# A change to a kernel

A Trainium2 kernel in raw Bass. Each change is traced through the code before it is run; then its result is given, and at the end why.

## The inputs

From the reference program:

~~~python
D_MODEL = 1024
BATCH = 1
SEQ = 512
DEPTH = 1
HEAD_DIM = D_MODEL // 16
RET_HEADS = 8
NSA_HEADS = 8
NSA_KV_GROUPS = 2
HEADS_PER_GROUP = NSA_HEADS // NSA_KV_GROUPS
RET_WIDTH = RET_HEADS * HEAD_DIM
NSA_WIDTH = NSA_HEADS * HEAD_DIM
MIX_WIDTH = RET_WIDTH + NSA_WIDTH
KV_WIDTH = NSA_KV_GROUPS * HEAD_DIM
RET_CHUNK = 128
RET_ROPE_BASE = 10000.0
NSA_ROPE_BASE = 500000.0
ROPE_DIM = HEAD_DIM // 4
CMP_BLOCK = 32
CMP_STRIDE = 16
CMP_HIDDEN = 256
SLC_BLOCK = 64
SLC_TOPK = 16
WINDOW = 512
NSA_QBLK = 64
NEG = -1e30
BIG = 1e9
EPS = 1e-6
SPLITS = (RET_WIDTH, RET_WIDTH, RET_WIDTH, RET_WIDTH, NSA_WIDTH, 6 * KV_WIDTH, 3 * NSA_HEADS, NSA_WIDTH)
PROJ_WIDTH = sum(SPLITS)
MLA_HEADS = 8
QK_NOPE = 64
QK_ROPE = 32
QK_HEAD = QK_NOPE + QK_ROPE
V_HEAD = 64
Q_LORA = 256
KV_LORA = 128
ROPE_THETA = 10000.0
Q_BLOCK = 128
RWKV_HEADS = 8
RWKV_HEAD = 64
RWKV_DIM = RWKV_HEADS * RWKV_HEAD
DECAY_LORA = 64
AAA_LORA = 64
GATE_LORA = 128
GN_EPS = 64e-5
PEER_HEADS = 8
TOPK = 16
def setup_inputs(seed=0):
    out = dict(first_inputs(seed))
    for name, value in second_inputs(seed + 1).items():
        if name != "x":
            out[name + "_2"] = value
    return out
def setup_inputs(seed=0):
    import zlib
    import numpy as np
    out = dict(_drawn_inputs(seed))
    spreads = {}
    factors = {'g_post': 3.475,
     'cmp_pe_k': 8.0,
     'cmp_w1_k': 3.345,
     'cmp_w2_k': 3.394,
     'cmp_pe_v': 8.0,
     'norm_mix_2': 5.172,
     'q_a_norm_2': 64.0,
     'w_uq_2': 19.383,
     'kv_a_norm_2': 64.0,
     'q_norm_2': 64.0,
     'k_norm_2': 64.0,
     'w_decay_up_2': 64.0,
     'w_aaa_up_2': 3.54,
     'aaa_base_2': 5.076,
     'k_k_2': 64.0,
     'k_a_2': 7.406,
     'r_k_2': 4.053,
     'ln_x_w_2': 64.0,
     'ln_x_b_2': 200.0,
     'norm_ffn_2': 37.6,
     'w_ukv_2': 4.844,
     'w_o_mla_2': 4.837,
     'decay_base_2': 8.0,
     'w_query_2': 8.0,
     'sub_keys1_2': 8.0,
     'sub_keys2_2': 8.0,
     'expert_down_2': 8.0,
     'expert_up_2': 8.0}
    for name, (base, spread) in spreads.items():
        noise = np.random.default_rng([zlib.crc32(name.encode()), seed]).standard_normal(out[name].shape)
        drawn = base * np.exp(spread * noise) if base else spread * noise
        out[name] = __import__('jax').numpy.asarray(drawn.astype(out[name].dtype))
    for name, factor in factors.items():
        out[name] = (out[name] * factor).astype(out[name].dtype)
    return out
~~~

## The kernel

This version passes the check below. Parts that the changes do not touch are left out, as marked.

~~~python
from contextlib import ExitStack
from dataclasses import dataclass
import numpy as np
import concourse.bass as bass
from concourse import mybir
F32 = mybir.dt.float32
F32R = mybir.dt.float32r
BF16 = mybir.dt.bfloat16
I32 = mybir.dt.int32
U32 = mybir.dt.uint32
ALU = mybir.AluOpType
ACT = mybir.ActivationFunctionType
AXX = mybir.AxisListType.X
ADD, SUB, MUL, MAX, MIN, EQ, POW = (ALU.add, ALU.subtract, ALU.mult, ALU.max, ALU.min, ALU.is_equal, ALU.pow)
P = 128
NT = 4
D = 1024
NJ = 8
# ... lines 19 to 76 left out
    def then_inc(self, sem, n):
        return self
# ... lines 79 to 84 left out
    def up(self, *key):
        self.n += self.step
        self.values[key] = self.n
        return self.sem, self.step
# ... lines 89 to 92 left out
    def now(self):
        return (self, self.n)
# ... lines 95 to 100 left out
    def wait_ge(self, *values):
        for v in values:
            if v is None:
                continue
            s, n = v
            n = s.total if n is None else n
            if self.e is not None and self.seen.get(id(s), 0) < n:
                self.seen[id(s)] = n
                self.e.wait_ge(s.sem, n)
# ... lines 110 to 113 left out
class Slots:
    every = []
    def __init__(self, views, order=None, turns=None):
        self.views, self.order, self.turns, self.of, self.back = views, order, turns, {}, {}
        if order is not None:
            self.of = {k: i % len(views) for i, k in enumerate(order)}
            self.before = {k: order[i - len(views)] for i, k in enumerate(order) if i >= len(views)}
        Slots.every.append(self)
        self.reset()
    def reset(self):
        self.n, self.held, self.used = 0, {}, set()
    def take(self, *key, at=None):
        if self.order is not None:
            prev = self.before.get(key)
        else:
            if at is None:
                at = self.turns[self.n] if self.turns else self.n % len(self.views)
                self.n += 1
            assert key not in self.used, key
            self.used.add(key)
            self.of[key] = at
            prev = self.held.get(at)
            self.held[at] = key
        if prev is None:
            return ()
        return self.back.get(prev, ()) if Eng.counting else self.back[prev]
    def __call__(self, *key):
        return self.views[self.of.get(key, 0) if Eng.counting else self.of[key]]
    def give(self, key, *values):
        self.back[key] = values
class Space:
    def __init__(self, ap, base, size):
        self.ap, self.at, self.end = ap, base, base + size
    def get(self, *shape):
        n = int(np.prod(shape))
        assert self.at + n <= self.end, (self.at, n, self.end)
        v = self.ap[:, self.at:self.at + n]
        self.at += n
        if len(shape) == 1:
            return v
        names = "abcd"[:len(shape)]
        return v.rearrange(f"p ({' '.join(names)}) -> p {' '.join(names)}",
                           **{names[k]: shape[k] for k in range(len(shape))})
# ... lines 157 to 162 left out
def ts(E, out_, a, s1, s2, op0, op1=None):
    if not E.e:
        return SKIP
    return E.e.tensor_scalar(out_, a, s1, s2, op0, op1) if op1 is not None else E.e.tensor_scalar(out_, a, s1, None, op0)
# ... lines 167 to 170 left out
def act(E, out_, a, f, **kw):
    return E.e.activation(out_, a, f, **kw) if E.e else SKIP
def cps(E, out_, a):
    return E.e.activation(out_, a, ACT.Copy) if E.e else SKIP
# ... lines 175 to 180 left out
def mm(E, out_, l, r, start, stop):
    return E.e.matmul(out_, l, r, start=start, stop=stop) if E.e else SKIP
def dma(E, out_, in_):
    return E.e.dma_start(out_, in_) if E.e else SKIP
# ... lines 185 to 191 left out
    for _ in range(n):
        next(stream, None)
def drain(stream):
    for _ in stream:
# ... lines 196 to 205 left out
def build(nc, A, out):
    Sig.every.clear()
    Slots.every.clear()
    ctx = ExitStack()
    with ctx:
        T, V, S, G, Q = [Eng() for _ in range(5)]
# ... lines 212 to 216 left out
        def arrival(name):
            return Sig(ctx.enter_context(nc.semaphore(name)), 16)
# ... lines 219 to 227 left out
        NCST = sum(CST.values())
# ... lines 229 to 234 left out
        with nc.sbuf_tensor("low", [P, nlow], F32) as low, nc.sbuf_tensor("high", [P, nph], F32) as high:
# ... lines 236 to 239 left out
        root = Space(low[:, :], 0, nlow)
        cst = root.get(NCST)
        C = {}
        o = 0
        for k, n in CST.items():
            C[k] = cst[:, o:o + n]
            o += n
        ident = C["ident"]
        nhalf = C["nhalf"]
        identb = root.get(64).bitcast(BF16)
        cmaskb = root.get(64).bitcast(BF16)
        hT = root.get(NJ, 512)
        gt1_2 = root.get(D)
        gt2_2 = root.get(D)
        colm = root.get(64)
# ... lines 255 to 261 stand in the diff
        assert root.at == nlow
        hTl = rview(hT_at, NJ, 512)
        wlo = [rview(wslot_at + 4096 * i, 4096) for i in range(NW)]
        hTh = rview(hi_at, NJ, 512)
        whi = [rview(hi_at + 4096 * (i + 1), 4096) for i in range(2)]
        banks = [ctx.enter_context(nc.psum_tensor(f"ps{i}", [P, 512], F32))[:, :] for i in range(8)]
        ps, po = Slots(banks[0:6]), Slots(banks[6:8])
        def jn(ap, n=512):
            return ap[:, 0:NJ * n].rearrange("p (j n) -> p j n", j=NJ)
        def rows8(src):
            return src.rearrange("(j p) n -> p j n", p=P)
        def q_weights(key, *pairs, at=None):
            Q.wait_ge(*W.take(*key, at=at))
            k = W.of[key]
            for view, src in pairs:
                dma(Q, view(W.views[k]), src).then_inc(*dw[k].up(*key))
        def loaded(*key):
            return dw[W.of[key]](*key) if key in W.of else None
        def cosr(k):
            return trig[:, k, 0, :]
        def sinr(k):
            return trig[:, k, 1, :]
# ... lines 284 to 290 stand in the diff
        pos = phase.get(16)
        G1 = phase.get(D)
        tmp0 = phase.rest()
        xt0 = tmp0.get(NT, D)
        ang, kk_, rr_ = [tmp0.get(9, 32) for _ in range(3)]
        nsat = tmp0.get(5, 16)
# ... lines 297 to 302 stand in the diff
        MOD += [("row", "w_ada", 2, 0, half, G1) for half in range(2)]
        MOD += [("col", "w_ada_2", w, 1, half, base) for w, base in ((0, 16), (1, 24), (3, 32), (4, 40)) for half in range(2)]
        MOD += [("row", "w_ada_2", w, 1, half, dst) for w, dst in ((2, gt1_2), (5, gt2_2)) for half in range(2)]
# ... lines 306 to 320 stand in the diff
                    ts(V, acc, w[:, j, :], c, None, MUL).then_inc(*dvem.up("sum", m, j))
# ... lines 322 to 334 stand in the diff
                i = mm(T, b, ones, acc, True, True)
            i.then_inc(*pem.up("close", m))
            acc_of(m).give((m,), pem.now())
# ... lines 338 to 344 stand in the diff
                d_ = to[:, half * 512:half * 512 + 512]
                V.wait_ge(d_rows.end())
                tt(V, d_, b, d_, ADD).then_inc(*dvem.up("close", m))
            ps.give(("mod", m), dvem.now())
        def v_finish_cols(base, bcol, bat, gp, dve, key):
            sh, sc = colm[:, base:base + 8], colm[:, base + 8:base + 16]
            V.wait_ge(dvem.now(), d_cols.end())
            tt(V, sh, sh, bcol[:, bat:bat + 8], ADD).then_inc(*dve.up("sh", key))
            tt(V, sc, sc, bcol[:, bat + 8:bat + 16], ADD).then_inc(*dve.up("sc", key))
            V.wait_ge(dve("sc", key))
            stt(V, sc, sc, 1.0, gp, ADD, MUL).then_inc(*dve.up("cols", key))
        def s_norm(t, x, xh, ss, sa, sg, *ready):
            S.wait_ge(*ready)
            act(S, xh[:, t, :], x[:, t, :], ACT.Square, accum_out=ss[:, t:t + 1]).then_inc(*sa.up("sq", t))
            if t % 2 == 0:
                S.wait_ge(sg("rms", t), sa("sq", t))
                act(S, xh[:, t, :], x[:, t, :], ACT.Copy, scale=ss[:, 4 + t:5 + t]).then_inc(*sa.up("xh", t))
        def v_norm(t, x, xh, ss, sa, sv, sg):
            r = ss[:, 4 + t:5 + t]
            V.wait_ge(sa("sq", t))
            ts(V, r, ss[:, t:t + 1], 1.0 / D, 1e-6, MUL, ADD).then_inc(*sv.up("ms", t))
            if t % 2:
                V.wait_ge(sg("rms", t))
                ts(V, xh[:, t, :], x[:, t, :], r, None, MUL).then_inc(*sv.up("xh", t))
# ... lines 369 to 372 left out
        def pe_hT(xh, st, sp, sa, sv):
            T.wait_ge(*[(sv if t % 2 else sa)("xh", t) for t in range(NT)], d_cst.end())
            for j in range(NJ):
                T.wait_ge(*ps.take("hT", st, j))
                b = ps("hT", st, j)
                for t in range(NT):
                    i = tr(T, b[:, t * P:(t + 1) * P], xh[:, t, j * P:(j + 1) * P], ident)
                i.then_inc(*sp.up("hT", j))
        def s_hT(st, base, sp, sa, cols):
            for j in range(1, NJ, 2):
                S.wait_ge(sp("hT", j), cols)
                act(S, hT[:, j, :], ps("hT", st, j), ACT.Identity, scale=colm[:, base + 8 + j:base + 9 + j],
                    bias=colm[:, base + j:base + j + 1]).then_inc(*sa.up("hT", j))
                ps.give(("hT", st, j), sa.now())
        def v_hT(st, base, sp, sv, cols):
            for j in range(0, NJ, 2):
                V.wait_ge(sp("hT", j), cols)
                ts(V, hT[:, j, :], ps("hT", st, j), colm[:, base + 8 + j:base + 9 + j], colm[:, base + j:base + j + 1],
                   MUL, ADD).then_inc(*sv.up("hT", j))
                ps.give(("hT", st, j), sv.now())
        def sp_start():
            dma(Q, cst, A["cst"]).then_inc(*d_cst.up())
            for dst, src in ((ct[:, 0:8], "c"), (ct[:, 8:16], "c_2"), (b1c, "b_ada_c"), (gp1, "g_pre"),
                             (b2c, "b_ada_2_c"), (gp2, "norm_mix_2"), (gp3, "norm_ffn_2")):
                dma(Q, dst, A[src]).then_inc(*d_cols.up())
            dma(Q, posi[:, 0:9].bitcast(I32), A["pos"]).then_inc(*d_pos.up())
# ... lines 399 to 407 stand in the diff
            for w in range(2):
                S.wait_ge(dve0("angle", w))
# ... lines 410 to 416 stand in the diff
                g_norm(t, ss0, dve0, pool0)
            meet(G, "start")
        def dve_start():
            V.wait_ge(d_cst.end())
            cp(V, identb, ident).then_inc(*dve0.up("identb"))
            cp(V, cmaskb, C["caus"]).then_inc(*dve0.up("cmaskb"))
            V.wait_ge(act0("tanh"))
# ... lines 424 to 429 stand in the diff
            inv = C["inv"]
            tt(V, ang[:, 0:4, :], bx(pos[:, 0:4], 2, (P, 4, 32)), bx(inv[:, 0:32], 1, (P, 4, 32)), MUL).then_inc(*dve0.up())
            p4 = pos[:, 4:5]
            tt(V, ang[:, 4, 0:8], p4.to_broadcast([P, 8]), inv[:, 32:40], MUL).then_inc(*dve0.up())
            tt(V, ang[:, 4, 8:16], p4.to_broadcast([P, 8]), inv[:, 32:40], MUL).then_inc(*dve0.up())
            tt(V, ang[:, 4, 16:32], p4.to_broadcast([P, 16]), inv[:, 40:56], MUL).then_inc(*dve0.up())
            tt(V, ang[:, 5:9, 0:16], bx(pos[:, 5:9], 2, (P, 4, 16)), bx(inv[:, 40:56], 1, (P, 4, 16)), MUL).then_inc(*dve0.up())
            tt(V, ang[:, 5:9, 16:24], bx(pos[:, 0:4], 2, (P, 4, 8)), bx(inv[:, 32:40], 1, (P, 4, 8)), MUL).then_inc(*dve0.up())
            tt(V, ang[:, 5:9, 24:32], bx(pos[:, 0:4], 2, (P, 4, 8)), bx(inv[:, 32:40], 1, (P, 4, 8)), MUL).then_inc(*dve0.up())
            pi2 = 2 * np.pi
            m1 = 6.28125
# ... lines 441 to 443 left out
            for w, shift in ((0, 0.25), (1, 0.0)):
                if w:
                    V.wait_ge(act0("sin", 0))
                V.wait_ge(dve0.now())
                ts(V, kk_, ang, float(np.float32(1 / pi2)), shift, MUL, ADD).then_inc(*dve0.up())
                V.wait_ge(dve0.now())
                ts(V, kk_, kk_, big, None, ADD).then_inc(*dve0.up())
                V.wait_ge(dve0.now())
                ts(V, kk_, kk_, big, None, SUB).then_inc(*dve0.up())
                V.wait_ge(dve0.now())
                stt(V, rr_, kk_, -m1, ang, MUL, ADD).then_inc(*dve0.up())
                V.wait_ge(dve0.now())
                stt(V, rr_, kk_, -m2, rr_, MUL, ADD).then_inc(*dve0.up())
                V.wait_ge(dve0.now())
                stt(V, rr_, kk_, -m3, rr_, MUL, ADD).then_inc(*dve0.up())
                V.wait_ge(dve0.now())
                if shift:
                    ts(V, rr_, rr_, float(np.pi / 2), None, ADD).then_inc(*dve0.up())
                    V.wait_ge(dve0.now())
                lim = float(np.float32(3.1415925))
                ts(V, rr_, rr_, lim, -lim, MIN, MAX).then_inc(*dve0.up("angle", w))
            for t in range(NT):
# ... lines 466 to 479 stand in the diff
            PIECES[i], PIECES[i + 1] = PIECES[i + 1], PIECES[i]
        def pe_mod_side():
            for kind, m in PIECES:
                if kind == "c":
                    pe_mod_close(m)
                yield
        def dve_mod_side():
            for kind, m in PIECES:
                if kind == "a":
                    v_mod_sum(m, range(0, 4))
                elif kind == "b":
                    v_mod_sum(m, range(4, 8))
                else:
                    v_mod_close(m)
# ... lines 494 to 500 left out
        d_c1, d_cw = arrival("c1"), arrival("cmpw")
        ph = phase.rest()
        ph.end -= 1152
        c1 = ph.get(sum(C1.values()))
# ... lines 505 to 511 left out
        mix = ph.get(NT, D)
# ... lines 513 to 532 left out
        tmps = Slots([tmpb[:, i, :] for i in range(3)],
                     [(w, t) for w in ("rq", "rk", "sg1", "nq") for t in range(NT)] +
                     [(w, t) for t in range(NT) for w in ("ks", "kw")] + [("sg2", 0), ("sg2", 1), ("kc", 0), ("sg2", 2), ("sg2", 3)])
        rots = Slots([rotb[:, i, :] for i in range(2)], [(w, t) for w in ("rq", "nq") for t in range(NT)])
        PROJ1 = {"rq": (0, 512), "rk": (512, 512), "rv": (1024, 512), "sg1": (1536, 512), "nq": (2048, 512),
                 "kva": (2560, 512), "kvb": (3072, 280), "sg2": (3352, 512)}
        def tok(t):
            return slice(t * P, (t + 1) * P)
        def turned(key):
            return {"rq": rqT, "rk": rkT, "nq": nqT}[key]
        def pe_proj(w, t):
            n = PROJ1[w][1]
            T.wait_ge(loaded("p1", w), *ps.take(w, t))
            wv, b = jn(W("p1", w), n), ps(w, t)
            for j in range(NJ):
                i = mm(T, b[:, 0:n], hT[:, j, tok(t)], wv[:, j, :], j == 0, j == NJ - 1)
            i.then_inc(*pe1.up("proj", w, t))
            if t == NT - 1:
                W.give(("p1", w), pe1.now())
        def pe_turn(w, t, src, *ready):
            T.wait_ge(*ready, *ps.take("turn", w, t))
            b = ps("turn", w, t)
            for p in range(4):
                i = tr(T, b[:, p * P:(p + 1) * P], src[:, p * P:(p + 1) * P], ident)
            i.then_inc(*pe1.up("turn", w, t))
        def s_turn(w, t):
            S.wait_ge(pe1("turn", w, t))
            cps(S, turned(w)[:, :, tok(t)], v4(ps("turn", w, t))).then_inc(*act1.up("turn", w, t))
            ps.give(("turn", w, t), act1.now())
        def v_rope(w, t):
            s, u = halves(ps(w, t), H, 64), h3(tmps(w, t))
            dst = h3(rots("rq", t) if w == "rq" else rk[:, t, :])
            c_, s_ = bx(cosr(t), 1, (P, H, 32)), bx(sinr(t), 1, (P, H, 32))
            V.wait_ge(pe1("proj", w, t), act0("sin", 1), *tmps.take(w, t))
            if w == "rq":
                V.wait_ge(*rots.take("rq", t))
# ... lines 569 to 573 left out
        def g_rope(w, t):
            u = h3(tmps(w, t))
            dst = h3(rots("rq", t) if w == "rq" else rk[:, t, :])
# ... lines 577 to 580 left out
        def g_rope_part(sg, tm, key, x, n, half, cosa, sina, *ready, parts=P):
# ... lines 582 to 584 left out
            G.wait_ge(*ready, act0("sin", 1), *tm.take(*key))
# ... lines 586 to 593 left out
        def s_silu(w, t):
            S.wait_ge(pe1("proj", w, t), *tmps.take(w, t))
            act(S, tmps(w, t), ps(w, t), ACT.Tanh, scale=0.5).then_inc(*act1.up("tanh", w, t))
# ... lines 597 to 601 left out
        def pe_ret(t):
            for e in range(2):
                T.wait_ge(act1("turn", "rq", t), act1("turn", "rk", t), *ps.take("rs", t, e))
                rows, b = slice(64 * e, 64 * e + 64), ps("rs", t, e)
# ... lines 606 to 625 left out
        def v_ret(t):
# ... lines 627 to 660 left out
            ts(V, st[:, 0:8], st[:, 0:8], -1.0 / 64, None, MUL).then_inc(*dve1.up())
# ... lines 662 to 666 left out
            ts(V, st[:, 8:16], st[:, 8:16], 4.0 / 64, 4e-5, MUL, ADD).then_inc(*dve1.up("ms", t))
# ... lines 668 to 699 left out
        def s_kv(t):
# ... lines 701 to 704 left out
            for kind in range(3):
                src = a[:, kind * 128:(kind + 1) * 128].rearrange("p (g d) -> p g d", g=2)
                cps(S, kv_kind(kind), bx(src, 2, (P, 2, 2, 64))).then_inc(*act1.up())
            cps(S, vs[:, 0, t, :], a[:, 384:512]).then_inc(*act1.up())
            ps.give(("kva", t), act1.now())
            S.wait_ge(pe1("proj", "kvb", t))
            src = b[:, 0:128].rearrange("p (g d) -> p g d", g=2)
            cps(S, kv_kind(3), bx(src, 2, (P, 2, 2, 64))).then_inc(*act1.up())
            cps(S, vs[:, 1, t, :], b[:, 128:256]).then_inc(*act1.up())
            act(S, gl[:, t, :], b[:, 256:280], ACT.Tanh, scale=0.5).then_inc(*act1.up("kv", t))
            ps.give(("kvb", t), act1.now())
            S.wait_ge(pe1("kvT", t, 1))
            cps(S, KT[:, :, :, tok(t)], ps("kvT", t, 1).rearrange("p (x g t) -> p x g t", x=2, g=2)).then_inc(*act1.up("KT", t))
# ... lines 718 to 729 left out
        def pe_mix1():
            for w in ("rq", "rk"):
                for t in range(NT):
                    pe_proj(w, t)
                    yield
                    for x in ([t - 1] if t else []) + ([t] if t == NT - 1 else []):
                        src = rots("rq", x) if w == "rq" else rk[:, x, :]
                        pe_turn(w, x, src, pool1("rope", w, x))
                        if w == "rq":
                            rots.give(("rq", x), pe1.now())
# ... lines 740 to 759 left out
        def dve_mix1():
            for w in ("rq", "rk"):
# ... lines 762 to 780 left out
        def act_mix1():
            for w in ("rq", "rk"):
                for t in range(NT):
                    s_turn(w, t)
            for t in range(NT):
                S.wait_ge(pe1("proj", "rv", t))
                cps(S, rv[:, t, :], ps("rv", t)).then_inc(*act1.up("rv", t))
# ... lines 788 to 790 left out
            for t in range(NT):
                S.wait_ge(pe1("proj", "nq", t), *rots.take("nq", t))
                act(S, rots("nq", t), ps("nq", t), ACT.Copy, scale=0.125).then_inc(*act1.up("nq", t))
# ... lines 794 to 800 left out
        def pool_mix1():
# ... lines 802 to 804 left out
            dma(G, w2s[:, 0], rows8(A["cmp_w2_k"])).then_inc(*d_cw.up())
            dma(G, w2s[:, 1], rows8(A["cmp_w2_v"])).then_inc(*d_cw.up())
# ... lines 807 to 809 left out
            for w in ("rq", "rk"):
# ... lines 811 to 816 left out
            for t in range(NT):
                g_kv(t)
            G.wait_ge(act1("kv", NT - 1))
            ts(G, gl, gl, 1.0, None, ADD).then_inc(*pool1.up("gl"))
            meet(G, "mix1")
        def q_compress(x):
            q_weights(("cmp", x), (lambda s: s.rearrange("p (m n) -> p m n", m=16),
                                   A[("cmp_w1_k", "cmp_w1_v")[x]].rearrange("(m p) n -> p m n", p=P)))
        def sp_mix1():
            for names in (("rq",), ("rk",), ("rv",), ("sg1",), ("nq",), ("kva", "kvb"), ("sg2",)):
                if names == ("sg2",):
                    q_compress(0)
# ... lines 829 to 834 stand in the diff
        d_g1b, d_xt, d_xs1 = arrival("g1b"), arrival("xt"), arrival("xs1")
        a1 = retsp
        fl = a1.get(2048)
        flat = [fl[:, x * 1024:x * 1024 + 1024].rearrange("p (m g n) -> p m g n", m=16, g=2) for x in range(2)]
        hid = a1.get(2, 256)
        hidT = a1.get(2, 2, 64)
        hv4 = a1.get(2, 2, 4, 32)
        kcs = a1.get(2, 64)
        kcT = a1.get(64)
        vcbd = a1.get(2, 4, 64)
        ht_ = a1.get(2, 256)
        ring_a = [(a1.get(512), a1.get(512)) for _ in range(3)]
# ... lines 847 to 851 left out
        G1b = kc2[0].rearrange("p a b -> p (a b)")[:, 0:D]
        xt = a1.get(NT, D)
        def pe_compress():
            for x in range(2):
                w = W("cmp", x).rearrange("p (m n) -> p m n", m=16)
                T.wait_ge(loaded("cmp", x), dve2("flat", x), *ps.take("hid", x))
# ... lines 858 to 860 left out
                W.give(("cmp", x), pe2.now())
# ... lines 862 to 880 left out
        def v_compress():
            V.wait_ge(d_cw.end())
            for x in range(2):
                for g in range(2):
                    for aa in range(2):
                        src = kc2[x][:, g, 1 + 16 * aa:1 + 16 * aa + 512].rearrange(
                            "p (n b two) -> p b n two", n=32, b=8, two=2)[:, :, :, 0]
                        tt(V, flat[x][:, 8 * aa:8 * aa + 8, g, :], src,
# ... lines 889 to 912 left out
        def s_compress():
            for x in range(2):
                S.wait_ge(pe2("hid", x))
                act(S, ht_[0:64, x, :], ps("hid", x)[0:64, 0:256], ACT.Tanh, scale=0.5).then_inc(*act2.up("tanh", x))
            s_silu("sg2", 1)
            S.wait_ge(pe2("cmp", 0))
            act(S, kcs[0:64], bx(ps("cmp", 0)[0:64, 0:64], 1, (64, 2, 64)), ACT.Copy, scale=0.5).then_inc(*act2.up("kcs"))
            ps.give(("cmp", 0), act2.now())
            s_silu("sg2", 2)
        class Attn:
# ... lines 923 to 928 left out
                b = ps("S", self.sp, i)
# ... lines 930 to 938 left out
            def pe_product(self, i):
                it = self.items[i]
                T.wait_ge((self.sa if i % 2 else self.sv)("PT", i))
                if it.h == 0:
                    T.wait_ge(*po.take(self.sp, *it.bank))
                o_ = po(self.sp, *it.bank)[:, it.h * 64:it.h * 64 + 64]
# ... lines 945 to 947 left out
            def v_feed(self, i):
# ... lines 949 to 951 left out
                red(V, it.nmx, ps("S", self.sp, i)[:, 0:n], MAX, negate=True).then_inc(*self.sv.up("max", i))
                if it.scale != 1.0:
                    V.wait_ge(self.sv("max", i))
                    ts(V, it.nmx, it.nmx, it.scale, None, MUL).then_inc(*self.sv.up("max", i))
            def s_feed(self, i):
# ... lines 957 to 961 left out
                act(S, self.ring[i % 3][0][:, 0:n], ps("S", self.sp, i)[:, 0:n], ACT.Exp, bias=it.nmx, scale=it.scale,
                    accum_out=it.sum).then_inc(*self.sa.up("exp", i))
                ps.give(("S", self.sp, i), self.sa.now())
            def back(self, E, i):
# ... lines 966 to 971 left out
                (cps if E is S else cp)(E, self.ring[i % 3][1][:, 0:n], ps("PT", self.sp, i)[:, 0:n]).then_inc(*sig.up("PT", i))
# ... lines 973 to 1005 left out
        class Head:
# ... lines 1007 to 1013 left out
            sum: object
            nmx: object
            scale: float
            ready: object
        nsa_items = []
        for t in range(NT):
            for kind in range(2):
                for h in range(H):
                    rows, g, sv_ = slice(64 * (h % 2), 64 * (h % 2) + 64), h // 4, sm[:, t % 2, :]
# ... lines 1023 to 1138 left out
        def pool_nsa():
# ... lines 1140 to 1142 left out
            dma(G, G1b, A["g_post"].partition_broadcast(P)).then_inc(*d_g1b.up())
# ... lines 1144 to 1160 left out
        def into_hT(E, st, sp, sig, *ready):
            for j in range(1 if E is V else 0, NJ, 2):
                E.wait_ge(sp("into", j), *ready)
                (cps if E is S else cp)(E, hT[:, j, :], ps("into", st, j)).then_inc(*sig.up("into", j))
                ps.give(("into", st, j), sig.now())
        def pe_out1():
            pe_into_hT(mix, 1, pe3, *[pool2("mixed", t) for t in range(NT)])
            T.wait_ge(act3("into", 6), dve3("into", 7))
            for t in range(NT):
                for n in range(2):
                    T.wait_ge(loaded("out1", n), *ps.take("out1", t, n))
# ... lines 1172 to 1179 left out
        def dve_out1():
            V.wait_ge(dvem.now(), d_g1b.end())
            tt(V, G1, G1, G1b, MUL).then_inc(*dve3.up("G1"))
# ... lines 1183 to 1185 left out
            for t in range(NT):
                for n in range(2):
                    cs = slice(n * 512, n * 512 + 512)
                    V.wait_ge(act3("osq", t, n), dve3("G1"))
                    tt(V, y2[:, t, cs], ps("out1", t, n), G1[:, cs], MUL).then_inc(*dve3.up("y2", t, n))
# ... lines 1191 to 1194 left out
                ts(V, m, m, 1.0 / D, 1e-6, MUL, ADD).then_inc(*dve3.up("oms", t))
# ... lines 1196 to 1249 left out
        def pe_ps_side():
            for i, (blk, c0, n, t) in enumerate(JOBS):
                T.wait_ge(loaded("ps", blk), *ps.take("ps", i))
                w = jn(W("ps", blk), n)
                for j in range(NJ):
                    x = mm(T, ps("ps", i)[:, 0:n], hT[:, j, tok(t)], w[:, j, :], j == 0, j == NJ - 1)
# ... lines 1256 to 1259 left out
        def act_ps_side():
            for i, (blk, c0, n, t) in enumerate(JOBS):
# ... lines 1262 to 1264 left out
                cps(S, pst[:, i % 2, 0:n], ps("ps", i)[:, 0:n]).then_inc(*act4.up("ps", i))
# ... lines 1266 to 1282 left out
        def v_omla(it):
# ... lines 1284 to 1289 left out
            tt(V, h3(omla[:, t, :]), halves(po(pe4, t), H, 64), bx(mst[:, t, 48:56], 2, (P, H, 64)), MUL).then_inc(*dve4.up("omla", t))
# ... lines 1291 to 1298 left out
        def pe_mla():
            T.wait_ge(loaded("lat"))
# ... lines 1301 to 1317 left out
            for t in range(NT):
                for n in range(2):
                    T.wait_ge(dve4("lT", 2), loaded("ukv"), *ps.take("q", t, n))
# ... lines 1321 to 1338 left out
        def act_mla():
            S.wait_ge(d_xs1.end())
            for t in range(NT):
                S.wait_ge(pe4("lat", t))
                cps(S, lat[:, t, :], ps("lat", t)[:, 0:416]).then_inc(*act4.up("lat", t))
# ... lines 1344 to 1352 left out
            for t in range(NT):
                if t >= 2:
                    S.wait_ge(pe4("mT", t - 2, 1, 1))
                for n in range(2):
                    S.wait_ge(pe4("q", t, n))
                    cps(S, qk[:, t % 2, 0, 4 * n:4 * n + 4, :], halves(ps("q", t, n), 4, 96)).then_inc(*act4.up("q", t))
# ... lines 1359 to 1365 left out
                for which, dst in ((0, mqT), (1, mkT)):
                    for n in range(2):
                        S.wait_ge(pe4("mT", t, which, n))
                        cps(S, dst[0:96, 4 * n:4 * n + 4, tok(t)], halves(ps("mT", t, which, n), 4, P, 96)).then_inc(*act4.up("mT", t, which, n))
                        ps.give(("mT", t, which, n), act4.now())
        def dve_mla():
            V.wait_ge(act4("lsq"))
            ts(V, mst[:, :, 0:1], mst[:, :, 0:1], 1.0 / 256, 1e-6, MUL, ADD).then_inc(*dve4.up())
            ts(V, mst[:, :, 1:2], mst[:, :, 1:2], 1.0 / 128, 1e-6, MUL, ADD).then_inc(*dve4.up())
            ts(V, mst[:, :, 2:3], mst[:, :, 2:3], 1.0 / 32, 1e-6, MUL, ADD).then_inc(*dve4.up("lms"))
            V.wait_ge(pool4("lrms"), d_nrm.end())
            for t in range(NT):
                ts(V, lat[:, t, 0:256], lat[:, t, 0:256], mst[:, t, 0:1], None, MUL).then_inc(*dve4.up())
                ts(V, lat[:, t, 256:384], lat[:, t, 256:384], mst[:, t, 1:2], None, MUL).then_inc(*dve4.up())
# ... lines 1380 to 1382 left out
            for j in range(3):
                V.wait_ge(pe4("lT", j))
                ts(V, lT[:, j, :], ps("lT", j), qan[:, j:j + 1], None, MUL).then_inc(*dve4.up("lT", j))
                ps.give(("lT", j), dve4.now())
            yield
            for t in range(NT):
# ... lines 1389 to 1404 left out
                ts(V, ms[:, 0:16], ms[:, 0:16], 1.0 / 64, 1e-6, MUL, ADD).then_inc(*dve4.up())
                ts(V, ms[:, 16:24], ms[:, 16:24], 1.0 / 32, 1e-6, MUL, ADD).then_inc(*dve4.up("ms", t))
# ... lines 1407 to 1418 left out
        def pool_mla():
            G.wait_ge(d_xs1.end())
            dma(G, nrm[:, 0, :], A["q_norm_2"].partition_broadcast(P)).then_inc(*d_nrm.up())
            dma(G, nrm[:, 1, :], A["k_norm_2"].partition_broadcast(P)).then_inc(*d_nrm.up())
# ... lines 1423 to 1511 left out
        def sp_rows():
# ... lines 1513 to 1515 left out
            for (nm, n), view in zip(ROWS, row_of):
                dma(Q, view, A[nm].partition_broadcast(P)).then_inc(*d_row.up())
# ... lines 1518 to 1540 left out
        def s_low(t):
# ... lines 1542 to 1544 left out
            act(S, pr[:, 1664:1792], pr[:, 1664:1792], ACT.Tanh, scale=0.5).then_inc(*act5.up("low", t))
        def v_low(t):
            gd = prs[t % 2][:, 1664:1792]
            V.wait_ge(act5("low", t))
            ts(V, gd, gd, 0.5, 0.5, MUL, ADD).then_inc(*dve5.up("low", t))
# ... lines 1550 to 1561 left out
        def pe_up(t):
            T.wait_ge(dve5("loT", t), loaded("up"))
            for x in range(3):
                T.wait_ge(*ps.take("up", t, x))
            mm(T, ps("up", t, 0), loT[0:64, 0], wup[0:64, 0:512], True, True).then_inc(*pe5.up())
            mm(T, ps("up", t, 1), loT[64:128, 0], wup[64:128, 0:512], True, True).then_inc(*pe5.up())
            mm(T, ps("up", t, 2), loT[:, 1], wup[:, 512:1024], True, True).then_inc(*pe5.up("up", t))
        def v_up(t):
            V.wait_ge(pe5("up", t), d_row.end())
            tt(V, L, ps("up", t, 0), dbase, ADD).then_inc(*dve5.up())
            ps.give(("up", t, 0), dve5.now())
            tt(V, a_, ps("up", t, 1), abase, ADD).then_inc(*dve5.up("up", t))
            ps.give(("up", t, 1), dve5.now())
        def s_up(t):
# ... lines 1576 to 1578 left out
            cps(S, gs[t % 2], ps("up", t, 2)).then_inc(*act5.up("g", t))
            ps.give(("up", t, 2), act5.now())
            S.wait_ge(dve5("up", t))
            act(S, L, L, ACT.Tanh, scale=0.5).then_inc(*act5.up())
            act(S, a_, a_, ACT.Tanh, scale=0.5).then_inc(*act5.up("up", t))
        def v_key(t):
# ... lines 1585 to 1587 left out
            ts(V, L, L, -0.5 * EM05, -0.5 * EM05, MUL, ADD).then_inc(*dve5.up("L", t))
            ts(V, a_, a_, 0.5, 0.5, MUL, ADD).then_inc(*dve5.up())
# ... lines 1590 to 1593 left out
            ts(V, rs, rs, 1e-24, None, MAX).then_inc(*dve5.up("kkms", t))
# ... lines 1595 to 1602 left out
        def v_mean(t):
# ... lines 1604 to 1607 left out
            ts(V, rs[:, 16:24], rs[:, 16:24], -1.0 / 64, None, MUL).then_inc(*dve5.up())
# ... lines 1609 to 1616 left out
        def v_var(t):
# ... lines 1618 to 1621 left out
            ts(V, rs[:, 24:32], rs[:, 24:32], 1.0 / 64, 64e-5, MUL, ADD).then_inc(*dve5.up("yms", t))
# ... lines 1623 to 1678 left out
        def pe_gates():
            for n in range(4):
                w = jn(W.views[GATE_SLOT[n % 2]])
                for t in range(NT):
                    T.wait_ge(loaded("gate", n), *po.take("gate", n, t))
# ... lines 1684 to 1691 left out
        def act_gates():
            for n in range(4):
                for t in range(NT):
# ... lines 1695 to 1700 left out
                    act(S, wup[:, 1024 + 512 * k:1536 + 512 * k], po("gate", n, t), ACT.Tanh, scale=0.5).then_inc(*actg.up(n, t))
                    po.give(("gate", n, t), actg.now())
                    yield
        def sp_gates():
            for n in range(4):
                Q.wait_ge(*W.take("gate", n, at=GATE_SLOT[n % 2]))
                dma(Q, jn(W.views[GATE_SLOT[n % 2]]), rows8(A["w_in_2"][:, 2208 + n * 512:2720 + n * 512])).then_inc(
# ... lines 1708 to 1725 left out
        def pe_rwkv():
# ... lines 1727 to 1735 left out
            for t in range(NT):
# ... lines 1737 to 1760 left out
                                    i = mm(T, ps("mm", t, half_, e)[CH[c], o:o + 128].rearrange("p (a b) -> p a b", a=2),
                                           BK[CH[e], p, kind, CH[c]], X1[CH[e], p, :, CH[c]], True, True)
# ... lines 1763 to 1814 left out
                for c in range(2):
# ... lines 1816 to 1823 left out
                    if c == 0:
                        T.wait_ge(*po.take("y", t))
# ... lines 1826 to 1889 left out
                           halves(ps("mm", t, half_, e), 2, 256), mk, MUL).then_inc(*dve5.up("mm", t, half_, e))
# ... lines 1891 to 1931 left out
        def act_rwkv():
# ... lines 1933 to 1940 left out
            for t in range(NT):
# ... lines 1942 to 1946 left out
                act(S, e1, ps("cum", t), ACT.Exp, scale=-1.0).then_inc(*act5.up("e1n", t))
# ... lines 1948 to 1953 left out
                for n, dst in ((0, X1[:, :, 0]), (2, BK[:, :, 0])):
                    S.wait_ge(pe5("x", t, n))
                    cps(S, dst, v4(ps("x", t, n))).then_inc(*act5.up("x", t, n))
                    ps.give(("x", t, n), act5.now())
                step(gates, 4)
                for l in range(1, 6):
                    for e in range(2):
                        step(gates)
                        S.wait_ge(pe5("t1", t, l, e))
                        cps(S, T1b[e], v64(ps("t1", t, l, e))).then_inc(*act5.up("t1", t, l, e))
# ... lines 1964 to 1968 left out
                cps(S, BV, ps("bv", t)).then_inc(*act5.up("bv", t))
# ... lines 1970 to 1973 left out
                cps(S, U, ps("u", t)).then_inc(*act5.up("u", t))
# ... lines 1975 to 1977 left out
                for c in range(2):
                    cps(S, WT[:, c], v64(ps("wt", t, c))).then_inc(*act5.up("wt", t))
# ... lines 1980 to 1987 left out
                cps(S, y_, po("y", t)).then_inc(*act5.up("y", t))
# ... lines 1989 to 2051 left out
        STREAM = [rows8(A[nm]) for nm in ("w_o_mla_2", "w_o_rwkv_2")]
# ... lines 2053 to 2069 left out
        def q_block(i):
            src = STREAM[i]
# ... lines 2072 to 2122 left out
        def pe_split_into(w):
            src = omla if w == 0 else orr
# ... lines 2125 to 2594 left out
        def turns():
# ... lines 2596 to 2726 left out
        for _ in range(2):
# ... lines 2728 to 2787 left out
    A = {}
    for name, (shape, dt) in shapes.items():
        A[name] = nc.dram_tensor("in_" + name, shape, dt, kind="ExternalInput").ap()
    for name, shape in (("xs", (512, D)), ("ps", (513, RW)), ("orw", (512, 512)), ("gd", (16, P, P, 32)), ("gt", (2, P, NT, D)), ("au", (NE_, P, 2048))):
        A[name] = nc.dram_tensor("scratch_" + name, shape, F32, kind="Internal").ap()
# ... lines 2793 to 2802 left out
~~~

## The check

Each version is built for the chip and then run in the instruction-level simulator with its race detector on. The run must end, and the outputs must be finite and agree with the reference within bounds. A version can fail by a data race, a semaphore race, a deadlock, NaN or inf, wrong values, a read of memory that it has not written, or a refusal by the build. The simulator fills memory that was never written with NaN and refuses most reads of bytes that still belong to an earlier tile.

## Change 1, to the kernel above

~~~diff
--- before.py
+++ after.py
@@ -255,7 +255,7 @@
         ccol = root.get(16)
         trig = root.get(9, 2, 32)
         NW = 3
-        W = Slots([root.get(4096) for _ in range(NW)], turns=[int(k) for k in "012012021012102101222201212120120120"])
+        W = Slots([root.get(4096) for _ in range(NW)], turns=[int(k) for k in "10212021012102101222201212120120120"])
         dw = [arrival(f"w{i}") for i in range(NW)]
         phase = Space(high[:, :], 0, nph)
         whole = phase.rest()
@@ -284,7 +284,7 @@
         d_cst, d_cols, d_pos, d_x, d_rows = [arrival(n) for n in ("cst", "cols", "pos", "x", "rows")]
         pe0, dve0, act0, pool0 = four("start")
         pem, dvem = steps(T, "pe_mod"), steps(V, "dve_mod")
-        ct = phase.get(32)
+        ct, cch = phase.get(32), phase.get(8)
         gcols = phase.get(24 + 8 + 48 + 8 + 8)
         b1c, gp1, b2c, gp2, gp3 = (gcols[:, 0:24], gcols[:, 24:32], gcols[:, 32:80], gcols[:, 80:88], gcols[:, 88:96])
         posi = phase.get(16)
@@ -297,6 +297,8 @@
         xh0 = tmp0.get(NT, D)
         ss0 = tmp0.get(16)
         accs0 = Slots([tmp0.get(512) for _ in range(2)])
+        ada3 = tmp0.get(4096)
+        d_ada3 = arrival("ada3")
         end = Space(high[:, :], nph - 1152, 1152)
         ones, accs1 = end.get(P), Slots([end.get(512) for _ in range(2)])
         MOD = [("col", "w_ada", w, 0, half, 8 * w) for w in range(2) for half in range(2)]
@@ -306,15 +308,31 @@
         NMOD = len(MOD)
         def acc_of(m):
             return accs0 if m < 4 else accs1
+        PE_BLOCKS = (1, 1, 2, 2)
+        def mod_weights(m):
+            return (ada3, d_ada3(3)) if m == 3 else (W("ada", m), loaded("ada", m))
+        def blocks_of(m):
+            return 4 - PE_BLOCKS[m] if m < 4 else 4
         def q_mod(m):
             _, src, w, _, half, _ = MOD[m]
             c = w * D + half * 512
-            q_weights(("ada", m), (jn, rows8(A[src][:, c:c + 512])))
+            if m == 3:
+                dma(Q, jn(ada3), rows8(A[src][:, c:c + 512])).then_inc(*d_ada3.up(3))
+            else:
+                q_weights(("ada", m), (jn, rows8(A[src][:, c:c + 512])))
+        def pe_mod_blocks(m):
+            w, arrived = mod_weights(m)
+            T.wait_ge(arrived, dve0("cch"), *ps.take("mod", m))
+            for n in range(blocks_of(m), 4):
+                for j in range(NJ):
+                    i = mm(T, ps("mod", m)[:, n:n + 1], jn(w)[:, j, n * P:(n + 1) * P], cch[:, j:j + 1], j == 0, j == NJ - 1)
+            i.then_inc(*pem.up("blocks", m))
         def v_mod_sum(m, js):
             cc = MOD[m][3]
             if js[0] == 0:
-                V.wait_ge(loaded("ada", m), dve0("cc"), *acc_of(m).take(m))
-            w, acc = jn(W("ada", m)), acc_of(m)(m)
+                V.wait_ge(mod_weights(m)[1], dve0("cc"), *acc_of(m).take(m))
+            c = slice(0, blocks_of(m) * P)
+            w, acc = jn(mod_weights(m)[0])[:, :, c], acc_of(m)(m)[:, c]
             for j in js:
                 c = ccol[:, cc * 8 + j:cc * 8 + j + 1]
                 if j == 0:
@@ -322,13 +340,15 @@
                 else:
                     V.wait_ge(dvem("sum", m, j - 1))
                     stt(V, acc, w[:, j, :], c, acc, MUL, ADD).then_inc(*dvem.up("sum", m, j))
-            if js[-1] == NJ - 1:
-                W.give(("ada", m), dvem.now())
+            if js[-1] == NJ - 1 and m != 3:
+                W.give(("ada", m), dvem.now(), pem("blocks", m) if m < 4 else None)
         def pe_mod_close(m):
-            T.wait_ge(dvem("sum", m, NJ - 1), *ps.take("mod", m))
+            T.wait_ge(dvem("sum", m, NJ - 1))
+            if m >= 4:
+                T.wait_ge(*ps.take("mod", m))
             acc, b = acc_of(m)(m), ps("mod", m)
             if MOD[m][0] == "col":
-                for n in range(4):
+                for n in range(blocks_of(m)):
                     i = mm(T, b[:, n:n + 1], acc[:, n * P:(n + 1) * P], nhalf[:, 0:1], True, True)
             else:
                 T.wait_ge(pool1("ones"))
@@ -338,7 +358,7 @@
         def v_mod_close(m):
             kind, _, _, _, half, to = MOD[m]
             b = ps("mod", m)
-            V.wait_ge(pem("close", m))
+            V.wait_ge(pem("close", m), pem("blocks", m) if m < 4 else None)
             if kind == "col":
                 ts(V, colm[:, to + 4 * half:to + 4 * half + 4], b[:, 0:4], -2.0, None, MUL).then_inc(*dvem.up("close", m))
             else:
@@ -399,9 +419,6 @@
             dma(Q, xt0, A["x"].rearrange("(t p) d -> p t d", p=P)).then_inc(*d_x.up())
             for m in range(4):
                 q_mod(m)
-            dma(Q, G1, A["b_ada_r"][2 * D:3 * D].partition_broadcast(P)).then_inc(*d_rows.up())
-            dma(Q, gt1_2, A["b_ada_2_r"][2 * D:3 * D].partition_broadcast(P)).then_inc(*d_rows.up())
-            dma(Q, gt2_2, A["b_ada_2_r"][5 * D:6 * D].partition_broadcast(P)).then_inc(*d_rows.up())
         def act_start():
             S.wait_ge(d_cols.end())
             act(S, ct[:, 16:32], ct[:, 0:16], ACT.Tanh, scale=0.5).then_inc(*act0.up("tanh"))
@@ -410,7 +427,14 @@
                 act(S, trig[:, :, w, :], rr_, ACT.Sin).then_inc(*act0.up("sin", w))
             for t in range(NT):
                 s_norm(t, xt0, xh0, ss0, act0, pool0, d_x.end())
-            s_hT(0, 0, pe0, act0, dve0("cols", 0))
+            for j in range(NJ):
+                S.wait_ge(pe0("hT", j))
+                cps(S, hT[:, j, :], ps("hT", 0, j)).then_inc(*act0.up("raw", j))
+                ps.give(("hT", 0, j), act0.now())
+            for j in range(1, NJ, 2):
+                S.wait_ge(dve0("cols", 0), act0("raw", j))
+                act(S, hT[:, j, :], hT[:, j, :], ACT.Identity, scale=colm[:, 8 + j:9 + j],
+                    bias=colm[:, j:j + 1]).then_inc(*act0.up("hT", j))
             meet(S, "start")
         def pool_start():
             for t in range(NT):
@@ -424,6 +448,8 @@
             stt(V, ccol, ct[:, 16:32], 1.0, ct[:, 0:16], ADD, MUL).then_inc(*dve0.up("cc2"))
             V.wait_ge(dve0("cc2"))
             ts(V, ccol, ccol, 0.5, None, MUL).then_inc(*dve0.up("cc"))
+            V.wait_ge(dve0("cc"))
+            ts(V, cch, ccol[:, 0:8], -0.5, None, MUL).then_inc(*dve0.up("cch"))
             V.wait_ge(d_pos.end())
             cp(V, pos[:, 0:9], posi[:, 0:9].bitcast(I32)).then_inc(*dve0.up("pos"))
             V.wait_ge(dve0("pos"))
@@ -466,14 +492,21 @@
                 v_norm(t, xt0, xh0, ss0, act0, dve0, pool0)
             for m in range(4):
                 v_mod_sum(m, range(NJ))
-                v_mod_close(m)
+                if m:
+                    v_mod_close(m - 1)
+            v_mod_close(3)
             v_finish_cols(0, b1c, 0, gp1, dve0, 0)
-            v_hT(0, 0, pe0, dve0, dve0("cols", 0))
+            for j in range(0, NJ, 2):
+                V.wait_ge(act0("raw", j), dve0("cols", 0))
+                ts(V, hT[:, j, :], hT[:, j, :], colm[:, 8 + j:9 + j], colm[:, j:j + 1], MUL, ADD).then_inc(*dve0.up("hT", j))
             meet(V, "start")
         def pe_start():
+            pe_mod_blocks(0)
+            pe_hT(xh0, 0, pe0, act0, dve0)
             for m in range(4):
+                if m:
+                    pe_mod_blocks(m)
                 pe_mod_close(m)
-            pe_hT(xh0, 0, pe0, act0, dve0)
             meet(T, "start")
         PIECES = [(kind, m) for m in range(4, NMOD) for kind in ("a", "b", "c")]
         for i in range(2, len(PIECES) - 1, 3):
@@ -829,6 +862,9 @@
                 for w in names:
                     c, n = PROJ1[w]
                     q_weights(("p1", w), (lambda s, n=n: jn(s, n), rows8(A["w_in"][:, c:c + n])))
+                if names == ("rq",):
+                    for row, src, at in ((G1, "b_ada_r", 2), (gt1_2, "b_ada_2_r", 2), (gt2_2, "b_ada_2_r", 5)):
+                        dma(Q, row, A[src][at * D:at * D + D].partition_broadcast(P)).then_inc(*d_rows.up())
                 for _ in range(1 if names == ("sg2",) else NT * len(names)):
                     yield
         pe2, dve2, act2, pool2 = four("nsa")
~~~

### Trace

1. The hunks in order.
 - `W` turns string: a new 35-character string replaces the 36-character one.
 - `cch = phase.get(8)` added in the high region.
 - `ada3 = tmp0.get(4096)` and semaphore `d_ada3` added.
 - `PE_BLOCKS`, `mod_weights`, `blocks_of`, a branch in `q_mod`, and `pe_mod_blocks` added (PSUM key `("mod", m)`, `pem` key `blocks`); `v_mod_sum` narrowed to `blocks_of(m) * P` columns.
 - `W.give` skips m = 3 and adds the PE step; `pe_mod_close` takes a bank only for m >= 4 and closes fewer columns.
 - `v_mod_close` adds a wait on `blocks`.
 - The three row DMAs leave `sp_start`.
 - `act_start` copies all eight hT banks raw, then scales the odd rows in place.
 - `dve_start` makes `cch`, closes one m late, and scales the even rows in place.
 - `pe_start` reorders: blocks 0, `pe_hT`, then the closes.
 - `sp_mix1` issues the row DMAs after `rq`.

2. Turns. q_mod(0), q_mod(1), q_mod(2) still take from `W`, while m = 3 no longer does. One take fewer matches 36 going to 35 characters. The first slots become 1, 0, 2, and the next (`rq`) takes slot 1, whose previous key is `("ada", 0)`. Its give is `dvem.now(), pem("blocks", 0)`: both the V reads and the new T reads of that slot are covered. This place holds.

3. Is `cch` written before T reads it, and with the right sign? V writes `ts(V, cch, ccol[:, 0:8], -0.5, ...)` after `V.wait_ge(dve0("cc"))`, and T waits on `dve0("cch")`. The old path multiplies the summed product by `nhalf` and the close scales by -2.0; the name and the -2.0 agree with -0.5. The new path puts -0.5 into the moving column, so the same -2.0 restores it. `MOD[m][3]` is 0 for m < 4, so columns 0:8 of `ccol` are the right ones.

4. Accumulation groups in one bank. For m = 0, `blocks_of(0)` is 3, so T runs n = 3 with j = 0..7, start at j = 0. For m = 2 it is 2, so n = 2 finishes before n = 3 starts. Each group ends before the next `start`, which per the Trainium skill's PSUM page clears written-bits and not data. The later close writes columns 0..2 (or 0..1) with start set, leaving the finished columns alone. Values are sound.

5. PSUM banks in `pe_start`. `ps = Slots(banks[0:6])` has neither order nor turns, so `at = self.n % len(self.views)` with length 6. Takes on T, counted relative to the first:
 - `pe_mod_blocks(0)` takes `("mod", 0)`: slot 0.
 - `pe_hT(xh0, 0, ...)` takes hT j = 0: slot 1; j = 1: slot 2; j = 2: slot 3; j = 3: slot 4; j = 4: slot 5.
 - j = 5 takes slot 0 again.
 A different starting n would shift all of these alike; hT 5 is always the sixth take after `("mod", 0)`, so it shares its bank.

6. What does hT 5 wait for? `prev = self.held.get(at)` is `("mod", 0)`, and take returns `self.back[prev]`. The only give is `ps.give(("mod", m), dvem.now())` at the end of `v_mod_close(0)`. In `dve_start` the loop runs sum 0 (8 increments), then sum 1 (8 more), then close 0. If dvem steps by one, the close brings it to 17. So T waits for dvem >= 17 before the transposes of j = 5.

7. Can V reach 17? `v_mod_close(0)` begins `V.wait_ge(pem("close", 0), pem("blocks", 0) ...)`. `pem("close", 0)` is incremented only by the last matmul of `pe_mod_close(0)`. In `pe_start` that call stands in the `for m in range(4)` loop, after `pe_hT(...)` has been emitted whole. T takes its own instructions in program order, so it cannot pass the wait in front of hT 5 to issue the close. V stays at 16, T needs 17, and V needs pem's close of m = 0.

8. Might some other increment lift dvem past 17? `dvem` is `steps(V, "dve_mod")`, and the next V instructions using it (sum 2 and later) all follow the blocked close on V. Could the returned tuple be empty? `reset` leaves `back` alone, and when not counting the code indexes `self.back[prev]`, so the real value is used. Could `seen` drop the wait? T waits on no dvem value before this point in `pe_start`; its first is in `pe_mod_close(0)`, later. The cycle stands.

9. The old order, for contrast: mod 0..3 took four slots and were closed before hT began, so hT 2 meeting slot 0 waited for a close that T had already issued.

10. Other engines meanwhile. S waits on `pe0("hT", j)` and copies raw j = 0..4, then stops at j = 5. Its gives for those banks cannot help slot 0. V does not depend on S in `v_mod_sum`; its block is on T alone.

11. Remaining places. In-place hT: V waits `act0("raw", j)` before even rows, S waits `act0("raw", j)` before odd rows; all are SBUF operands. `ada3` is written by one DMA and read after `d_ada3(3)`. The arrays it stands beside come from separate `get` calls; the total size `nph` is on left-out lines, so the space sum cannot be formed. Row DMAs keep their consumers' `d_rows.end()` wait, and the closes for m = 4 and 5 come in the later phase.

12. Weighing: the arithmetic, weight slots and in-place scaling trace clean. The bank wait in step 6 is certain on every schedule, since it depends only on program order on T and V. No race or wrong value was found ahead of it. The forecast is that TensorE and VectorE wait on each other for ever in the start phase, at the sixth hT bank.

Verdict before the run: it deadlocks (chance of passing: 3 in 100).

### Result

The version deadlocked.

~~~text
DeadlockException: Deadlock detected!
simulate(): machine quiescent with 55 timeline(s) still parked — deadlock:
  core 0 I-1623: parked on SemWait { wait: SyncWait { sync_type: semaphore, id: 108, ant_name: Some("pe_start"), wait_mode: sem_ge_imm, wait_value: Some(6), wait_reg: None }, receive_overhead_ns: 8 }
  core 0 I-4136: parked on SemWait { wait: SyncWait { sync_type: semaphore, id: 112, ant_name: Some("pe_mod"), wait_mode: sem_ge_imm, wait_value: Some(2), wait_reg: None }, receive_overhead_ns: 7 }
[cut]
~~~

## Trying a fix

Steps 5 to 7 found it. I-1623 is ScalarE, whose raw copy of hT 5 needs "pe_start" at 6; I-4136 is VectorE in `v_mod_close(0)`, needing "pe_mod" at 2: blocks 0, then close 0. Bank take and close must both follow `pe_hT`.

~~~diff
--- before.py
+++ after.py
@@ -502,9 +502,7 @@
             meet(V, "start")
         def pe_start():
-            pe_mod_blocks(0)
             pe_hT(xh0, 0, pe0, act0, dve0)
             for m in range(4):
-                if m:
-                    pe_mod_blocks(m)
+                pe_mod_blocks(m)
                 pe_mod_close(m)
             meet(T, "start")
~~~

The hT takes use banks 0 to 5, then 0 and 1, so hT 6 and 7 wait only for ScalarE's raw copies. The four mod takes use banks 2 to 5, also released by raw copies. The start phase still makes twelve takes, and no space is added. The remaining risk is a fault that the deadlock hid, such as in the moved row DMAs or the space beside `ada3`; its left-out lines keep this short of certain. Chance of passing: 86 in 100.

The patched version passed the check.

The run confirms that the cycle is gone, with `ada3`, `cch` and the in-place scaling kept; the patched version was not run on a chip. The patch cures the fault and gives up the place of blocks 0 ahead of the transposes. "must both follow `pe_hT`" is too strong: by the code, `pe_mod_close(0)` put between `pe_mod_blocks(0)` and `pe_hT` also breaks the cycle. No run tested a hunk alone.

## Why change 1 failed

The wait that a take returns must be reachable without any instruction queued behind that take on the same engine. This comes from `take`, which returns the previous holder's give, and from TensorE's program order. Before the change each close was emitted directly behind its own take, ahead of every later take.

The cycle is in the program's own semaphore waits. The Trainium skill's hang page lists unsatisfiable waits as a cause of hangs, so a chip would hang too (not run).

The trace in hindsight. Steps 5 to 7 decided it, and they hold. The turns strings have 36 and 35 characters, and `rq` falls on slot 1 behind `("ada", 0)`, as step 2 says. Step 6's 17 is two sums of eight and close 0, and assumes a step of one in left-out lines, but the cycle needs no exact value. Step 3 took the value of `nhalf` from its name, and step 11 left the space sum open. The patched version keeps `ada3`, `cch` and the in-place scaling, so the checker accepts them; that says nothing of a chip.

To carry over. When a bank is taken earlier on an in-order engine, count the later takes until the rotation returns to it, and check that the give which the returning take waits for does not need, directly or through another engine, an instruction queued behind the returning take on the same engine.
